# A change to a kernel

A Trainium2 kernel in raw Bass. Each change is traced through the code before it is run; then its result is given, and at the end why.

## The inputs

From the reference program:

~~~python
D_MODEL = 1024
BATCH = 1
SEQ = 512
DEPTH = 1
SSD_EXPAND = 2
D_SSD = SSD_EXPAND * D_MODEL
SSD_HEADDIM = 64
SSD_HEADS = D_SSD // SSD_HEADDIM
SSD_GROUPS = 8
SSD_STATE = 128
SSD_CONV = 4
SSD_CHUNK = 128
D_XBC = D_SSD + 2 * SSD_GROUPS * SSD_STATE
POOL_WINDOWS = (2, 4, 8, 16)
POOL_GROUPS = len(POOL_WINDOWS)
D_POOL = D_MODEL
POOL_GDIM = D_POOL // POOL_GROUPS
N_BRANCHES = 2
SPLIT_OFFSETS = (D_SSD, D_SSD + D_XBC, D_SSD + D_XBC + SSD_HEADS, D_SSD + D_XBC + SSD_HEADS + D_POOL)
D_IN_PROJ = D_SSD + D_XBC + SSD_HEADS + D_POOL + N_BRANCHES * D_MODEL
N_EXPERTS = 64
TOP_K = 8
N_EXPERT_GROUPS = 8
EXPERTS_PER_GROUP = N_EXPERTS // N_EXPERT_GROUPS
TOPK_GROUPS = 4
D_EXPERT = 256
D_SHARED = 256
ROUTED_SCALE = 2.5
MOE_BLOCK = 128
N_ADA = 6
EPS = 1e-6
DEPTH_2 = 2
N_A = DEPTH_2 // 2
N_B = DEPTH_2 - N_A
PLE_DIM = 256
RWKV_HEAD = 64
RWKV_HEADS = D_MODEL // RWKV_HEAD
DECAY_LORA = 64
ICLR_LORA = 64
GN_EPS = 64e-5
DIFF_HEAD = 64
ROPE_DIMS = DIFF_HEAD // 4
def setup_inputs(seed=0):
    out = dict(first_inputs(seed))
    for name, value in second_inputs(seed + 1).items():
        if name != "x":
            out[name + "_2"] = value
    return out
def setup_inputs(seed=0):
    import zlib
    import numpy as np
    out = dict(_drawn_inputs(seed))
    spreads = {}
    factors = {'D_skip': 3.647,
     'ssd_norm_g': 2.738,
     'pool_scale': 2.736,
     'norm_post_2': 3.162,
     'a_lnx_g_2': 3.975,
     'a_lnx_b_2': 2.958,
     'kv_norm_2': 3.965,
     'b_subln_2': 7.096,
     'ple_norm_2': 3.332}
    for name, (base, spread) in spreads.items():
        noise = np.random.default_rng([zlib.crc32(name.encode()), seed]).standard_normal(out[name].shape)
        drawn = base * np.exp(spread * noise) if base else spread * noise
        out[name] = jnp.asarray(drawn.astype(out[name].dtype))
    for name, factor in factors.items():
        out[name] = (out[name] * factor).astype(out[name].dtype)
    return out
~~~

## The kernel

This version passes the check below. Parts that the changes do not touch are left out, as marked.

~~~python
import numpy as np
import concourse.bass as bass
from concourse import mybir
F32 = mybir.dt.float32
I32 = mybir.dt.int32
ALU = mybir.AluOpType
ACT = mybir.ActivationFunctionType
AX = mybir.AxisListType
ds = bass.ds
P, T, D, KD, NT = 128, 512, 1024, 8, 4
HEAD = 64
E_ALL, F_E = 64, 256
EXTRA = 31
ROUTED_SCALE = 2.5
LAM_INIT = 0.8 - 0.6 * float(np.exp(-0.3))
R_, K_, V_, G_, W_, A_ = range(6)
WITH_MORE, ALONE = 8, 32
class Signal:
    def __init__(self, nc, book, name, by=1, first=0):
        self.sem, self.book, self.name, self.by, self.n = nc.alloc_semaphore(name), book, name, by, 0
        self.known = book.setdefault(name, {})
        self.named = {}
    def tick(self, *key):
        self.n += self.by
        if key:
            assert key not in self.named, (self.name, key)
            self.named[key] = self.n
        return self.sem, self.by
    def at(self, *key):
        if key not in self.named and key not in self.known:
            self.book.setdefault("unknown", set()).add((self.name, key))
        return self.sem, self.named.get(key, self.known.get(key, 1))
    def now(self):
        return self.sem, self.n
    def all(self):
        return self.sem, self.known.get("all", 1)
    def close(self):
        self.known.clear()
        self.known.update(self.named)
        self.known["all"] = self.n
class Steps:
    def __init__(self, K, name):
        make = lambda e: K.new_signal(f"{name}_{e}", 1)
        self.pe, self.act, self.dve, self.pool = make("products"), make("activations"), make("vectors"), make("pool")
FIRST = 4096
class Turns(Signal):
    first = FIRST
    def at(self, key, i):
        return self.sem, self.first + self.named.get((key,), self.known.get((key,), self.by)) + i * self.known.get("all", self.by)
    def now(self, i):
        return self.sem, self.first + self.n + i * self.known.get("all", self.by)
class TurnSteps:
    def __init__(self, K):
        self.pe, self.act, self.dve = K.new_turns("turn_products", 1), K.new_turns("turn_activations", 1), K.new_turns("turn_vectors", 1)
def const_table():
    parts, cols = [], {}
    def put(name, a):
        a = np.asarray(a, np.float32)
        cols[name] = (sum(x.shape[1] for x in parts), a.shape[1])
        parts.append(a)
    r, c = np.arange(P)[:, None], np.arange(P)[None, :]
    t = np.arange(T)
# ... lines 63 to 68 stand in the diff
    put("eye64", rr == c64)
    put("neg_up16", -1.0 * ((rr < c64) & (rr // 16 == c64 // 16)))
    put("neg_low16", -1.0 * ((rr > c64) & (rr // 16 == c64 // 16)))
    for b in (16, 32):
        put(f"neg_off{b}", -1.0 * ((rr // (2 * b) == c64 // (2 * b)) & (rr // b > c64 // b)))
    put("up64", rr < c64)
    put("upeq64", rr <= c64)
    put("future", np.where(c > r, -1e30, 0.0))
    put("before", r < c)
    put("slot_row", np.broadcast_to(np.arange(192), (P, 192)))
    turn = np.zeros((P, P))
    for comp in (0, 64):
        for j in range(8):
            turn[comp + 8 + j, comp + j] = -1.0
            turn[comp + j, comp + 8 + j] = 1.0
    put("turn", turn)
    g = np.arange(8)
    put("before8", wide * (g[None, :] < g[:, None]).reshape(1, 64))
    put("expert_row", wide * np.arange(64)[None, :])
    put("token_and_one", np.stack([r[:, 0] + P * (i // 2) if i % 2 == 0 else r[:, 0] * 0 + 1 for i in range(8)], 1))
    put("spare_row", T + r + 0 * c[:, 0:2])
    put("number", r)
    rank = np.arange(64)[None, :]
    put("room", wide * np.where(rank < WITH_MORE, 192, np.where(rank < ALONE, P, 64)))
    small = sum(x.shape[1] for x in parts)
    put("scan128", wide * (t % 128 != 0)[None, :])
    put("scan64", wide * (t % 64 != 0)[None, :])
    for w in (2, 4, 8, 16):
        put(f"inv{w}", wide * (1.0 / np.minimum(t + 1, w))[None, :])
    inv = np.float32(500000.0) ** (-np.arange(0, 16, 2, dtype=np.float32) / np.float32(16))
    ang = t.astype(np.float32)[:, None] * inv[None, :]
    cos, sin = np.ones((P, T)), np.zeros((P, T))
    for comp in (0, 64):
        for j in range(8):
            for half in (0, 8):
                cos[comp + half + j] = np.cos(ang[:, j])
# ... lines 105 to 112 stand in the diff
           ("a_k_k_2", 8), ("a_k_a_2", 8), ("a_lnx_g_2", 8), ("a_lnx_b_2", 8), ("a_r_k_2", 8), ("dt_bias", 1),
           ("A_log", 1))
VEC_AT = {name: sum(n for _, n in VECTORS[:i]) for i, (name, _) in enumerate(VECTORS)}
VEC_COLS = sum(n for _, n in VECTORS)
class Weights:
    N = 6
    def __init__(self, K):
        self.K, self.next = K, 0
        self.slots = [K.sb(f"weights{n}", [P, 2048]) for n in range(self.N)]
        self.arrived = [K.new_signal(f"weights{n}_arrived") for n in range(self.N)]
        self.last = K.book.setdefault("weights_last", {})
    def take(self, n):
        self.next += n
        return self.next - n
    def tile(self, i, rows, cols):
        return self.slots[i % self.N][:, 0:rows * cols].rearrange("p (k n) -> p k n", n=cols)
    def tick(self, i):
        return self.arrived[i % self.N].tick(i)
    def here(self, i):
        return self.arrived[i % self.N].at(i)
    def left(self, i, signal):
        self.last[i] = signal.name
        return signal.tick("w", i)
    def gone(self, i):
        signal = next((s for s in self.K.signals if s.name == self.last.get(i - self.N)), self.arrived[0])
        return signal.at("w", i - self.N)
class Kernel:
    def __init__(self, nc, book):
        self.nc, self.book, self.signals = nc, book, []
        self.psum = nc.alloc_psum_tensor("psum_all", [P, 8, 512], F32)
        self.held = [None] * 8
        self.W = Weights(self)
        self.consts = self.sb("const_cols", [P, CONST_SMALL])
        self.vec = self.sb("vector_cols", [P, VEC_COLS])
        self.h = self.sb("h", [P, KD, T])
        self.u = self.sb("u", [P, KD, T])
        self.sq = [self.sb(f"sq{n}", [P, T]) for n in range(2)]
        self.rstd = self.sb("rstd", [P, T])
        self.mod = self.sb("mod", [P, 48])
        self.c_act = self.sb("c_act", [P, KD])
        self.ada = [self.sb(f"ada_sums{n}", [P, 256]) for n in range(2)]
        self.stat = self.sb("stat", [P, 64])
        self.eps, self.logs, self.log_at = self.stat[:, 24:28], self.stat[:, 40:60], 0
# ... lines 156 to 158 left out
    def sb(self, name, shape, dt=F32):
        return self.nc.alloc_sbuf_tensor(name, shape, dt)
    def new_signal(self, name, by=16):
        s = Signal(self.nc, self.book, name, by)
        self.signals.append(s)
        return s
    def new_turns(self, name, by=16, first=FIRST):
        s = Turns(self.nc, self.book, name, by)
        s.first = first
        if first:
            self.nc.sync.sem_inc(s.sem, first)
        self.signals.append(s)
        return s
    def carve(self, *shape):
        n = int(np.prod(shape))
# ... lines 174 to 176 left out
        if len(shape) == 2:
            return a.rearrange("p (a b) -> p a b", b=shape[1])
        if len(shape) == 3:
            return a.rearrange("p (a b c) -> p a b c", b=shape[1], c=shape[2])
        return a
    def c(self, name):
        a, n = CONST_COLS[name]
        return self.consts[:, a:a + n]
# ... lines 185 to 187 left out
    def bank(self, b, signal, *key):
        if self.held[b] is not None:
            s, k = self.held[b]
            self.nc.tensor.wait_ge(*s.at(*k))
        self.held[b] = signal, key
        return self.psum[:, b, :]
def load(K, i, view):
    if i >= K.W.N:
        K.nc.sync.wait_ge(*K.W.gone(i))
    K.nc.sync.dma_start(K.W.slots[i % K.W.N][:, 0:view.shape[-1]], view).then_inc(*K.W.tick(i))
def two_tiles(K, i, rows, n):
    return K.W.slots[i % K.W.N][:, 0:2 * rows * n].rearrange("p (a k n) -> p a k n", a=2, k=rows)
def products(pe, out, terms):
    for n, (lhsT, rhs) in enumerate(terms):
        last = pe.matmul(out, lhsT, rhs, start=n == 0, stop=n == len(terms) - 1)
    return last
def column_terms(w, j, src, rows=KD):
    return [(w[:, k, j * P:(j + 1) * P], src[:, k, :]) for k in range(rows)]
def transposes(K, pairs):
    for out, a in pairs:
        last = K.nc.tensor.transpose(out, a, K.c("ident")[0:a.shape[0], 0:a.shape[0]])
    return last
def tile(a, t):
    return a[:, t * P:(t + 1) * P]
def pe_sum(K, q, name, k):
    pe = K.nc.tensor
    if k == 0:
        K.bank(7, q.act, name, "ln")
    pe.wait_ge(*q.act.at(name, "square", k))
    pe.matmul(K.psum[:, 7, :], K.c("ones"), K.sq[k % 2][:, :], start=k == 0, stop=k == KD - 1) \
        .then_inc(*q.pe.tick(name, "sum", k))
def act_square(K, q, name, k, src):
    act = K.nc.scalar
    if k >= 2:
        act.wait_ge(*q.pe.at(name, "sum", k - 2))
    act.activation(K.sq[k % 2][:, :], src, ACT.Square, scale=D ** -0.5).then_inc(*q.act.tick(name, "square", k))
def act_rstd(K, q, name):
    act = K.nc.scalar
    act.wait_ge(*K.eps_here)
    act.activation(K.logs[:, K.log_at:K.log_at + 1], K.eps[:, 0:1], ACT.Ln, bias=K.eps[:, 0:1]).then_inc(*q.act.tick())
    K.log_at += 1
    act.wait_ge(*q.pe.at(name, "sum", KD - 1))
    act.activation(K.rstd[:, :], K.psum[:, 7, :], ACT.Ln, bias=K.eps[:, 0:1]).then_inc(*q.act.tick(name, "ln"))
    act.wait_ge(*q.act.now())
    act.activation(K.rstd[:, :], K.rstd[:, :], ACT.Exp, scale=-0.5).then_inc(*q.act.tick(name, "rstd"))
def start_sp(K, A, w0):
    for s in range(8):
        load(K, w0 + s, A["t_ada"][s])
def start_act(K, A, q):
    act = K.nc.scalar
    act.dma_start(K.vec[:, :], A["vectors"]).then_inc(*K.vec_in.tick("all_in"))
# ... lines 239 to 245 stand in the diff
        act.wait_ge(*K.x_in[k // 2].at("in"))
        act_square(K, q, "mix", k, K.h[:, k, :])
    K.eps_here = q.dve.at("eps")
    act_rstd(K, q, "mix")
def dve_ada(K, q, s, i, after=None):
    dve, acc, w = K.nc.vector, K.ada[s % 2], K.W.tile(i, KD, 256)
    if after is not None:
        dve.wait_ge(*after)
    dve.wait_ge(*K.W.here(i))
    dve.tensor_scalar(acc[:, :], w[:, 0, :], K.c_act[:, 0:1], None, ALU.mult).then_inc(*q.dve.tick())
    for k in range(1, KD):
        dve.wait_ge(*q.dve.now())
        dve.scalar_tensor_tensor(acc[:, :], w[:, k, :], K.c_act[:, k:k + 1], acc[:, :], ALU.mult, ALU.add) \
            .then_inc(*(q.dve.tick() if k < KD - 1 else K.W.left(i, q.dve)))
def pe_ada(K, q, s, i, col):
    pe, acc = K.nc.tensor, K.ada[s % 2]
    pe.wait_ge(*q.dve.at("w", i))
# ... lines 263 to 285 stand in the diff
        .then_inc(*q.dve.tick("mod"))
    modulated_dve(K, q, "norm_mix_g", 8)
def modulated_dve(K, q, gain, scale_at):
    dve, g = K.nc.vector, K.stat[:, 0:KD]
    dve.wait_ge(*q.dve.now())
    dve.tensor_scalar(g, K.mod[:, scale_at:scale_at + KD], 1.0, None, ALU.add).then_inc(*q.dve.tick())
    dve.wait_ge(*q.dve.now())
    dve.tensor_tensor(g, g, K.col(gain, 0, KD), ALU.mult).then_inc(*q.dve.tick())
    for k in range(KD):
        if k == 0:
            dve.wait_ge(*q.dve.now())
        dve.scalar_tensor_tensor(K.u[:, k, :], K.h[:, k, :], g[:, k:k + 1], K.rstd[:, :], ALU.mult, ALU.mult) \
            .then_inc(*q.dve.tick(gain, "scaled", k))
def modulated_act(K, q, gain, shift_at):
    act = K.nc.scalar
    for k in range(KD):
        act.wait_ge(*q.dve.at(gain, "scaled", k))
        act.activation(K.u[:, k, :], K.u[:, k, :], ACT.Identity, bias=K.mod[:, shift_at + k:shift_at + k + 1]) \
            .then_inc(*q.act.tick("u", k))
class Ssd:
    def __init__(self, K):
        self.y = K.carve(16, T)
        self.headq, self.cdb = K.carve(4, NT, 32), K.carve(NT, 32)
        self.Dsk = K.carve(32)
        self.pre = [K.carve(T + 3) for _ in range(2)]
        self.post = [K.carve(4, T) for _ in range(2)]
        self.zs = [K.carve(NT, 256) for _ in range(2)]
        self.xs_tok, self.xdt, self.xdec = K.carve(NT, 256), K.carve(NT, 256), K.carve(NT, 256)
        self.B_tok, self.CB, self.prev = K.carve(NT, P), K.carve(NT, P), K.carve(NT, 256)
        self.ss, self.nss = K.carve(NT), K.carve(NT)
        at = K.big_at
        self.W, self.cs_all = K.carve(4, NT, P), K.carve(4, T)
        self.ytok, self.t1 = K.carve(NT, 256), K.carve(NT, 256)
        self.rows = K.big[0:32, at:at + 12 * T].rearrange("p (a b) -> p a b", b=T)
        self.scan = self.CB.rearrange("p a b -> p (a b)")
    def hq(self, a, g):
        return self.headq[:, a, :, 4 * g:4 * g + 4]
def decay_pe(K, X, q, qu, w):
    pe = K.nc.tensor
    wt = K.W.tile(w, KD, 32)
    pe.wait_ge(*K.W.here(w))
    K.bank(4, q.dve, "x")
    for k in range(KD):
        pe.wait_ge(*qu.act.at("u", k))
        ins = pe.matmul(K.psum[0:32, 4, :], wt[:, k, :], K.u[:, k, :], start=k == 0, stop=k == KD - 1)
    ins.then_inc(*K.W.left(w, q.pe))
def decay_pe_late(K, X, q):
# ... lines 333 to 335 left out
    pe.matmul(K.psum[:, 5, 0:P], K.c("ones")[0:32, :], X.rows[:, 11, 0:P], start=True, stop=True) \
# ... lines 337 to 341 left out
def decay_act(K, A, X, q):
    act = K.nc.scalar
    ax, e, cs, e1, dd = (X.rows[:, n, :] for n in (1, 2, 7, 8, 9))
    act.dma_start(X.scan, A["shape_consts"][:, CONST_COLS["scan128"][0]:CONST_COLS["scan128"][0] + T]) \
        .then_inc(*K.scan_in.tick("all_in"))
    act.dma_start(X.Dsk, A["D_skip"][0].partition_broadcast(P)).then_inc(*K.dskip_in.tick("all_in"))
# ... lines 348 to 350 left out
def decay_act_late(K, X, q):
# ... lines 352 to 354 left out
    act.dma_start(K.cs_dram, cs).then_inc(*K.cs_out.tick("all_in"))
# ... lines 356 to 358 left out
def decay_dve(K, X, q, w):
    dve = K.nc.vector
    x, ax, e, z, z2, acc, dt, cs, e1, dd, tmp = (X.rows[:, n, :] for n in range(11))
    A = K.stat[0:32, 18:19]
# ... lines 363 to 382 left out
    dve.tensor_scalar(acc, z2, 1.0 / 17, 1.0 / 15, ALU.mult, ALU.add).then_inc(*q.dve.tick())
    for d in (13, 11, 9, 7, 5, 3, 1):
        dve.wait_ge(*q.dve.now())
        dve.tensor_tensor(acc, acc, z2, ALU.mult).then_inc(*q.dve.tick())
        dve.wait_ge(*q.dve.now())
        dve.tensor_scalar(acc, acc, 1.0 / d, None, ALU.add).then_inc(*q.dve.tick())
    dve.wait_ge(*q.dve.now())
    dve.tensor_tensor(acc, acc, z, ALU.mult).then_inc(*q.dve.tick())
    dve.tensor_scalar(tmp, x, 0.0, None, ALU.max).then_inc(*q.dve.tick())
    dve.wait_ge(*q.dve.now())
    dve.scalar_tensor_tensor(dt, acc, 2.0, tmp, ALU.mult, ALU.add).then_inc(*q.dve.tick())
# ... lines 394 to 396 left out
    dve.wait_ge(*K.scan_in.at("all_in"))
# ... lines 398 to 416 left out
def ssd_sp(K, A, X, q, qd, w0):
# ... lines 418 to 424 left out
    for g in range(8):
        if g == 0:
            sp.wait_ge(*K.cs_out.at("all_in"))
# ... lines 428 to 430 left out
        sp.dma_start(X.cs_all, K.cs_dram[4 * g:4 * g + 4, :].partition_broadcast(P)).then_inc(*K.cs_in.tick(g))
        if g + 2 < 8:
            weights(g + 2)
def pe_conv_column(K, X, q, g, j, w0):
# ... lines 435 to 440 left out
    pe.wait_ge(*K.W.here(i))
    products(pe, K.psum[:, j % 2, :], column_terms(wt, n, K.u)) \
        .then_inc(*(K.W.left(i, q.pe) if j in (1, 3) else q.pe.tick("P", g, j)))
def conv_event(K, q, g, j, w0):
    return q.pe.at("w", w0 + 3 * g + (j - 1) // 2) if j in (1, 3) else q.pe.at("P", g, j)
def ssd_pe(K, X, q, it, w0):
# ... lines 447 to 490 left out
    if f < 8:
        pe_conv_column(K, X, q, f, 3, w0)
        wz = K.W.tile(w0 + 3 * f + 2, KD, 256)
        pe.wait_ge(*K.W.here(w0 + 3 * f + 2))
        for i in range(2):
# ... lines 496 to 499 left out
            ins.then_inc(*(q.pe.tick("Z", f, 0) if i == 0 else K.W.left(w0 + 3 * f + 2, q.pe)))
# ... lines 501 to 571 left out
def ssd_dve(K, X, q, it):
    dve, b, f = K.nc.vector, it, it + 1
    if b >= 0:
        by_head = lambda a: X.hq(a, b).unsqueeze(3).to_broadcast([P, NT, 4, 64])
# ... lines 576 to 580 left out
        dve.tensor_tensor(X.CB, K.psum[:, 7, :].rearrange("p (c l) -> p c l", l=P),
                          K.c("upper").unsqueeze(1).to_broadcast([P, NT, P]), ALU.mult).then_inc(*q.dve.tick("CB", b))
        dve.wait_ge(*K.cs_in.at(b))
        for r in range(4):
            dve.tensor_tensor(X.W[:, r], X.cs_all[:, r, :].rearrange("p (c l) -> p c l", l=P),
                              X.hq(1, b)[:, :, r].unsqueeze(2).to_broadcast([P, NT, P]), ALU.subtract) \
# ... lines 587 to 592 left out
    if b >= 0:
# ... lines 594 to 600 left out
        for c in (1, 2):
            dve.wait_ge(*q.dve.now())
            dve.tensor_tensor(h4(X.prev[:, c + 1, :]), h4(X.prev[:, c, :]),
                              X.cdb[:, c, 4 * b:4 * b + 4].unsqueeze(2).to_broadcast([P, 4, 64]), ALU.mult) \
# ... lines 605 to 612 left out
    if b >= 0:
        merge = lambda a: a.rearrange("p a b -> p (a b)")
        for i in range(2):
            two = slice(2 * i, 2 * i + 2)
            dve.wait_ge(*q.pe.at("Y", b, i))
            dve.tensor_tensor(heads(X.t1[:, two, :]), K.psum[:, 4 + i, :].rearrange("p (c h d) -> p c h d", c=2, d=64),
                              X.hq(2, b)[:, two, :].unsqueeze(3).to_broadcast([P, 2, 4, 64]), ALU.mult) \
# ... lines 620 to 623 left out
        for c in range(NT):
            dve.tensor_tensor(h4(X.ytok[:, c, :]), h4(X.xs_tok[:, c, :]),
                              X.Dsk[:, 4 * b:4 * b + 4].unsqueeze(2).to_broadcast([P, 4, 64]), ALU.mult) \
# ... lines 627 to 637 left out
        dve.tensor_tensor(X.ytok, X.ytok, X.nss.unsqueeze(2).to_broadcast([P, NT, 256]), ALU.mult) \
# ... lines 639 to 654 left out
def pool_pe(K, X, q, w0):
    pe = K.nc.tensor
    def project(gi):
        w = K.W.tile(w0 + 2 * gi, KD, 256)
        pe.wait_ge(*K.W.here(w0 + 2 * gi))
        for j in range(2):
            b = (2 * gi + j) % 4
            K.bank(b, q.act, "x", gi, j)
            products(pe, K.psum[:, b, :], column_terms(w, j, K.u)) \
                .then_inc(*(q.pe.tick("x", gi, 0) if j == 0 else K.W.left(w0 + 2 * gi, q.pe)))
    def mix(gi):
        w = K.W.tile(w0 + 2 * gi + 1, 2, 256)
        pe.wait_ge(*K.W.here(w0 + 2 * gi + 1))
        for j in range(2):
# ... lines 669 to 671 left out
            products(pe, K.psum[:, b, :], column_terms(w, j, X.pooled[gi % 2], 2)) \
                .then_inc(*(q.pe.tick("mixed", gi, 0) if j == 0 else K.W.left(w0 + 2 * gi + 1, q.pe)))
    project(0)
    project(1)
    mix(0)
    project(2)
    mix(1)
    project(3)
    mix(2)
    mix(3)
def pool_act(K, A, X, q, before, w0):
# ... lines 683 to 685 left out
    for n, win in enumerate(X.WINDOWS):
        at = CONST_COLS[f"inv{win}"][0]
        act.dma_start(X.inv[n], A["shape_consts"][:, at:at + T]).then_inc(*K.inv_in.tick(n))
# ... lines 689 to 743 left out
def combine_pe(K, Y, X, q, before, w0):
    pe = K.nc.tensor
    K.bank(6, q.dve, "mod")
    for j in range(KD):
        w = w0 + 5 * j
        wg = two_tiles(K, w, KD, P)
        for i in range(2):
            pe.wait_ge(*K.W.here(w))
            K.bank(i, q.act, "gate", j, i)
            products(pe, K.psum[:, i, :], column_terms(wg[:, i], 0, K.u)) \
                .then_inc(*(q.pe.tick("gate", j) if i == 0 else K.W.left(w, q.pe)))
        if j == 0:
            pe.wait_ge(*before.act.all())
        pe.wait_ge(*K.W.here(w + 1))
        K.bank(2, q.dve, "ssd", j)
        products(pe, K.psum[:, 2, :], column_terms(K.W.tile(w + 1, 16, P), 0, Y, 16)).then_inc(*K.W.left(w + 1, q.pe))
        pe.wait_ge(*K.W.here(w + 2))
        K.bank(3, q.dve, "pool", j)
        products(pe, K.psum[:, 3, :], column_terms(K.W.tile(w + 2, KD, P), 0, X.mixed)).then_inc(*K.W.left(w + 2, q.pe))
        for n in range(2):
            pe_ada(K, q, 8 + 2 * j + n, w + 3 + n, 2 * (2 * j + n))
# ... lines 765 to 772 left out
def combine_dve(K, X, q, w0):
    dve = K.nc.vector
    for j in range(KD):
        w, gate = w0 + 5 * j, X.gate[j % 2]
        for n in range(2):
            dve_ada(K, q, 8 + 2 * j + n, w + 3 + n, q.pe.at("ada", 6 + 2 * j + n) if j else None)
# ... lines 779 to 784 left out
    dve.wait_ge(*q.pe.at("ada", 23))
    dve.tensor_tensor(K.mod[:, 16:48], K.psum[:, 6, 0:32], K.col("b_ada", 16, 32), ALU.add).then_inc(*q.dve.tick("mod"))
# ... lines 787 to 789 left out
def residual_pe(K, X, q, before, w0):
    pe = K.nc.tensor
    pe.wait_ge(*before.dve.at("merged", KD - 1))
    for j in range(KD):
        w = w0 + j // 2
        if j % 2 == 0:
            pe.wait_ge(*K.W.here(w))
        K.bank(j % 4, q.dve, "h", j)
        products(pe, K.psum[:, j % 4, :], column_terms(K.W.tile(w, KD, 256), j % 2, X.merged)) \
            .then_inc(*(q.pe.tick("out", j) if j % 2 == 0 else K.W.left(w, q.pe)))
        if j:
            pe_sum(K, q, "ffn", j - 1)
    pe_sum(K, q, "ffn", KD - 1)
def residual_dve(K, q, before, w0):
    dve = K.nc.vector
    dve.wait_ge(*before.dve.at("mod"))
    for j in range(KD):
        dve.wait_ge(*(q.pe.at("out", j) if j % 2 == 0 else q.pe.at("w", w0 + j // 2)))
        dve.scalar_tensor_tensor(K.h[:, j, :], K.psum[:, j % 4, :], K.mod[:, 16 + j:17 + j], K.h[:, j, :],
# ... lines 809 to 830 left out
class Moe:
# ... lines 832 to 855 left out
    def part(self, r, n, rows, cols):
        return self.ring[(LOAD_OF[r] + n) % self.RING][:, 0:rows * cols].rearrange("p (k n) -> p k n", n=cols)
# ... lines 858 to 884 left out
        for half in range(2):
# ... lines 886 to 889 left out
def router_pe(K, X, q, qu, w):
    pe, wt = K.nc.tensor, K.W.tile(w, KD, E_ALL)
    pe.wait_ge(*qu.act.at("u", KD - 1))
    pe.wait_ge(*K.W.here(w))
    K.bank(4, q.act, "score")
    for t in range(NT):
        ins = products(pe, K.psum[:, 4, t * E_ALL:(t + 1) * E_ALL], [(tile(K.u[:, k, :], t), wt[:, k, :]) for k in range(KD)])
    ins.then_inc(*K.W.left(w, q.pe))
def router_act(K, A, X, q, before, w):
# ... lines 899 to 901 left out
    act.dma_start(X.bias, A["router_bias"][0].partition_broadcast(P)).then_inc(*K.bias_in.tick("all_in"))
# ... lines 903 to 906 left out
        for half in range(2):
# ... lines 908 to 910 left out
def router_dve(K, X, q, before):
# ... lines 912 to 922 left out
    dve.wait_ge(*K.bias_in.at("all_in"))
    tt(X.choice, X.score, X.bias.unsqueeze(1).to_broadcast([P, NT, E_ALL]), ALU.add).then_inc(*q.dve.tick())
# ... lines 925 to 930 left out
    other = X.gs.unsqueeze(2).to_broadcast([P, NT, G, G])
    this = X.gs.unsqueeze(3).to_broadcast([P, NT, G, G])
# ... lines 933 to 948 left out
    wide = lambda a: merge(a).unsqueeze(2).to_broadcast([P, NT * G, 8])
# ... lines 950 to 969 left out
    tt(X.score, X.score, X.total.unsqueeze(2).to_broadcast([P, NT, E_ALL]), ALU.mult).then_inc(*q.dve.tick("weighted"))
def count_pe(K, X, q):
# ... lines 972 to 974 left out
    products(pe, K.psum[0:E_ALL, 6, 0:1], [(X.chosen[:, t, :], K.c("ones")[:, 0:1]) for t in range(NT)])
    products(pe, K.psum[0:E_ALL, 6, E_ALL:2 * E_ALL], [(K.c("ones")[:, 0:E_ALL], X.chosen[:, t, :]) for t in range(NT)]) \
# ... lines 977 to 999 left out
def sort_pe(K, X, q):
# ... lines 1001 to 1005 left out
    pe.matmul(K.psum[:, 6, 256:256 + E_ALL], K.c("number")[e, 0:1].to_broadcast([E_ALL, P]), X.swap[e], start=True, stop=True) \
# ... lines 1007 to 1009 left out
        ins = pe.matmul(K.psum[:, 5, t * E_ALL:(t + 1) * E_ALL], tile(X.chosenT, t), X.swap[e], start=True, stop=True)
    ins.then_inc(*q.pe.tick("mine"))
    for t in range(NT):
        ins = pe.matmul(K.psum[:, 6, t * E_ALL:(t + 1) * E_ALL], tile(X.scoreT, t), X.swap[e], start=True, stop=True)
# ... lines 1014 to 1023 left out
def places_pe(K, X, q):
# ... lines 1025 to 1027 left out
    for t in range(NT):
        products(pe, K.psum[:, 4, t * E_ALL:(t + 1) * E_ALL],
                 [(K.c("before"), X.mine[:, t, :])] + [(K.c("ones"), X.mine[:, i, :]) for i in range(t)])
    products(pe, K.psum[:, 4, 256:256 + E_ALL], [(K.c("ones"), X.mine[:, i, :]) for i in range(NT)]) \
# ... lines 1032 to 1042 left out
def extra_places_dve(K, X, q):
# ... lines 1044 to 1058 left out
    room = K.c("room").unsqueeze(1).to_broadcast([P, NT, E_ALL])
    tt(X.tmp4, X.pos, room, ALU.is_ge).then_inc(*q.dve.tick())
    dve.wait_ge(*q.dve.now())
    tt(X.far, X.pos, X.base.unsqueeze(1).to_broadcast([P, NT, E_ALL]), ALU.add).then_inc(*q.dve.tick())
# ... lines 1063 to 1068 left out
def select_dve(K, X, q, b):
    dve, n, (ranks, first) = K.nc.vector, b % 2, BLOCKS[b]
# ... lines 1071 to 1074 left out
    for i, r in enumerate(ranks):
        dve.tensor_tensor(X.sel[n][:, :, m * i:m * i + m], K.c("slot_row")[:, first:first + m].unsqueeze(1).to_broadcast([P, NT, m]),
                          X.pos[:, :, r:r + 1].to_broadcast([P, NT, m]), ALU.is_equal).then_inc(*q.dve.tick())
# ... lines 1078 to 1083 left out
    ins = products(pe, K.psum[:, 7, 0:4], [(X.sel[n][:, t, :], X.rhs[n][:, t, :]) for t in range(NT)])
    if two:
        ins = products(pe, K.psum[0:HEAD, 7, 4:6], [(X.sel[n][:, t, HEAD:P], X.rhs[n][:, t, 0:2]) for t in range(NT)])
    ins.then_inc(*q.pe.tick("list", b))
def list_dve(K, X, q, b):
    dve, info, rows, two = K.nc.vector, X.info[b % X.TURN], K.rows[b % X.TURN], len(BLOCKS[b][0]) == 2
# ... lines 1090 to 1092 left out
    dve.tensor_copy(info[:, 0:6 if two else 3], K.psum[:, 7, 0:6 if two else 3]).then_inc(*q.dve.tick("rows", b))
# ... lines 1094 to 1103 left out
def gather_pool(K, X, q, b):
# ... lines 1105 to 1110 left out
    pool.indirect_dma_start(X.x_rows[b % X.AHEAD], None, K.u_rows,
                            bass.IndirectOffsetOnAxis(ap=K.rows[b % X.TURN][:, 1:2], axis=0),
# ... lines 1113 to 1117 left out
    for half in range(2):
# ... lines 1119 to 1125 left out
    for half in range(2):
# ... lines 1127 to 1134 left out
    pe, xT, bank = K.nc.tensor, X.xT[b % 2], b % 2
# ... lines 1136 to 1175 left out
    for half in range(2):
# ... lines 1177 to 1198 left out
def add_pool(K, X, q, e):
# ... lines 1200 to 1207 left out
    y, rows = X.y[e % 2], K.rows[e % X.TURN]
    if len(BLOCKS[e][0]) == 1:
        pool.indirect_dma_start(K.total_rows, bass.IndirectOffsetOnAxis(ap=rows[:, 1:2], axis=0), y, None,
                                compute_op=ALU.add).then_inc(*K.added.tick(e))
        return
    pool.indirect_dma_start(K.total_rows, bass.IndirectOffsetOnAxis(ap=rows[0:HEAD, 1:2], axis=0), y[0:HEAD], None,
                            compute_op=ALU.add).then_inc(*K.added.tick(e, "first"))
    pool.wait_ge(*K.added.at(e, "first"))
    pool.indirect_dma_start(K.total_rows, bass.IndirectOffsetOnAxis(ap=rows[0:HEAD, 2:3], axis=0), y[HEAD:P], None,
                            compute_op=ALU.add).then_inc(*K.added.tick(e))
def moe_pe(K, X, q, qu, w0):
# ... lines 1219 to 1222 left out
    pe.wait_ge(*K.W.here(w0 + 1))
    pe.wait_ge(*K.W.here(w0 + 2))
    for t in range(NT):
        K.bank(t, q.dve, "shared hid", t)
        products(pe, K.psum[:, t, 0:F_E], [(tile(K.u[:, k, :], t), wg[:, k, :]) for k in range(KD)]) \
            .then_inc(*(q.pe.tick() if t < NT - 1 else K.W.left(w0 + 1, q.pe)))
        products(pe, K.psum[:, t, F_E:2 * F_E], [(tile(K.u[:, k, :], t), wu[:, k, :]) for k in range(KD)]) \
            .then_inc(*(q.pe.tick("shared up", t) if t < NT - 1 else K.W.left(w0 + 2, q.pe)))
    count_pe(K, X, q)
    pe.wait_ge(*K.W.here(w0 + 3))
    for t in range(NT):
# ... lines 1234 to 1242 left out
        for half in range(2):
            b = 2 * (t % 2) + half
            K.bank(b, q.act, "shared y", t, half)
            products(pe, K.psum[:, b, :], [(X.hidT[t % 2][:, j, :], wd[:, j, half * 512:half * 512 + 512]) for j in range(2)]) \
                .then_inc(*(q.pe.tick("shared y", t, half) if (t, half) != (NT - 1, 1) else K.W.left(w0 + 3, q.pe)))
# ... lines 1248 to 1271 left out
        for half in range(2):
# ... lines 1273 to 1330 left out
def extra_dve_choose(K, X, q, i):
# ... lines 1332 to 1344 left out
    tt(X.tmp4, X.far, X.hot.unsqueeze(1).to_broadcast([P, NT, E_ALL]), ALU.mult).then_inc(*q.dve.tick())
# ... lines 1346 to 1348 left out
    tt(X.tmp4, X.weight, X.hot.unsqueeze(1).to_broadcast([P, NT, E_ALL]), ALU.mult).then_inc(*q.dve.tick())
# ... lines 1350 to 1353 left out
    tt(X.sel[0], K.c("slot_row")[:, 0:P].unsqueeze(1).to_broadcast([P, NT, P]), X.gx.unsqueeze(2).to_broadcast([P, NT, P]),
# ... lines 1355 to 1357 left out
    dve, info, rows = K.nc.vector, X.info[0], K.rows[0]
# ... lines 1359 to 1376 left out
def extra_pe(K, X, q, i):
    pe, x, xT, s = K.nc.tensor, X.x_rows[0], X.xT[0], K.W.slots
    tiles = lambda n, rows, cols: s[n][:, 0:rows * cols].rearrange("p (k n) -> p k n", n=cols)
# ... lines 1380 to 1382 left out
    for half in range(2):
# ... lines 1384 to 1396 left out
    for half in range(2):
        ins = products(pe, K.psum[:, 2 + half, :],
                       [(X.hidT[0][:, j, :], tiles(2, 2, D)[:, j, half * 512:half * 512 + 512]) for j in range(2)])
# ... lines 1400 to 1402 left out
    for half in range(2):
# ... lines 1404 to 1410 left out
def extra_pool(K, X, q, i):
    pool, rows = K.nc.gpsimd, K.rows[0]
    pool.wait_ge(*q.dve.at("rows", i))
    pool.sem_inc(K.waits_alone, 1)
    pool.indirect_dma_start(X.x_rows[0], None, K.u_rows, bass.IndirectOffsetOnAxis(ap=rows[:, 0:1], axis=0)) \
# ... lines 1416 to 1420 left out
    pool.indirect_dma_start(K.total_rows, bass.IndirectOffsetOnAxis(ap=rows[:, 1:2], axis=0), X.y[0], None,
# ... lines 1422 to 1453 left out
def join_pe(K, q, w0):
    pe = K.nc.tensor
    for t in range(NT):
        rows = K.W.tile(w0 + t, 1, D)[:, 0, :]
        pe.wait_ge(*K.W.here(w0 + t))
        for half in range(2):
            b = (2 * t + half) % 4
            K.bank(b, q.dve, "scaled", t, half)
            transposes(K, [(tile(K.psum[:, b, :], j), rows[:, (4 * half + j) * P:(4 * half + j + 1) * P]) for j in range(4)]) \
                .then_inc(*(q.pe.tick("row", t) if half == 0 else K.W.left(w0 + t, q.pe)))
    for name in ("final", "pre"):
        for k in range(KD):
            pe_sum(K, q, name, k)
def join_dve(K, q, w0):
    dve = K.nc.vector
    for t in range(NT):
        for half in range(2):
# ... lines 1471 to 1473 left out
            dve.tensor_tensor(s4, K.psum[:, (2 * t + half) % 4, :].rearrange("p (a b) -> p a b", b=P),
                              K.mod[:, 40 + 4 * half:44 + 4 * half].unsqueeze(2).to_broadcast([P, 4, P]), ALU.mult) \
# ... lines 1476 to 1494 left out
class Inputs:
    def __init__(self, K):
        self.dx = K.carve(KD, T)
        self.mix = [K.carve(KD, T) for _ in range(2)]
        self.out = [K.carve(T) for _ in range(4)]
        self.small = [K.carve(T) for _ in range(2)]
# ... lines 1501 to 1509 left out
def inputs_pe(K, X, q, w0):
    pe = K.nc.tensor
    for c in range(4):
        for j in range(KD):
            w, b = w0 + 4 * c + j // 2, j % 4
            if j % 2 == 0:
                pe.wait_ge(*K.W.here(w))
            K.bank(b, q.act, "out", c, j)
            for k in range(KD):
                if j == 0:
                    pe.wait_ge(*q.dve.at("mix", c, k))
                ins = pe.matmul(K.psum[:, b, :], K.W.tile(w, KD, 256)[:, k, j % 2 * P:(j % 2 + 1) * P], X.mix[c % 2][:, k, :],
                                start=k == 0, stop=k == KD - 1)
            ins.then_inc(*(q.pe.tick("out", c, j) if j % 2 == 0 else K.W.left(w, q.pe)))
    for n, c in enumerate((W_, A_)):
        w = w0 + 16 + 2 * n
        pe.wait_ge(*K.W.here(w))
        K.bank(4 + n, q.act, "small", c)
        pe.wait_ge(*q.dve.at("mix", c, KD - 1))
        products(pe, K.psum[0:HEAD, 4 + n, :], [(K.W.tile(w, KD, HEAD)[:, k, :], X.mix[c % 2][:, k, :]) for k in range(KD)]) \
            .then_inc(*K.W.left(w, q.pe))
    for n, c in enumerate((W_, A_)):
        w = w0 + 17 + 2 * n
        pe.wait_ge(*K.W.here(w))
        pe.wait_ge(*q.act.at("small", c))
        for j in range(KD):
            b = j % 4
            K.bank(b, q.act, "out", c, j)
            pe.matmul(K.psum[:, b, :], K.W.slots[w % K.W.N][0:HEAD, j * P:(j + 1) * P], small_of(X, n),
                      start=True, stop=True) \
                .then_inc(*(q.pe.tick("out", c, j) if j < KD - 1 else K.W.left(w, q.pe)))
def small_of(X, n):
    return X.small[n][0:HEAD, :]
def inputs_act(K, X, q, w0, scratch):
# ... lines 1544 to 1557 left out
    for n, (c, func) in enumerate(((W_, ACT.Tanh), (A_, ACT.Copy))):
        act.wait_ge(*q.pe.at("w", w0 + 16 + 2 * n))
        act.activation(small_of(X, n), K.psum[0:HEAD, 4 + n, :], func).then_inc(*q.act.tick("small", c))
# ... lines 1561 to 1566 left out
def inputs_dve(K, X, q, before, w0):
# ... lines 1568 to 1577 left out
    for c in range(6):
        if c in (2, 3, 4, 5):
            dve.wait_ge(*(q.pe.at("w", w0 + 4 * (c - 2) + 3)))
        for k in range(KD):
            dve.scalar_tensor_tensor(X.mix[c % 2][:, k, :], X.dx[:, k, :], K.col("a_mu_2", c * KD + k), K.u[:, k, :],
                                     ALU.mult, ALU.add).then_inc(*q.dve.tick("mix", c, k))
class Pairs:
    def __init__(self, K):
        self.ins, self.gate = [K.carve(5, T) for _ in range(2)], [K.carve(T) for _ in range(2)]
# ... lines 1587 to 1589 left out
        self.be, self.ka, self.TaT = K.carve(T), K.carve(T), K.carve(T)
# ... lines 1591 to 1603 left out
SLOW = float(np.exp(-0.5))
# ... lines 1605 to 1652 left out
    K.nc.tensor.wait_ge(*q.dve.at("be", p))
# ... lines 1654 to 1728 left out
def T16_pe(K, X, q, p):
# ... lines 1730 to 1732 left out
    blocks_pe(K, q, p, "T16", X.X, K.c("eye64").unsqueeze(1).to_broadcast([P, 8, HEAD]), q.act)
# ... lines 1734 to 1745 left out
def T32_pe(K, X, q, p):
# ... lines 1747 to 1749 left out
    blocks_pe(K, q, p, "T32", X.X, K.c("eye64").unsqueeze(1).to_broadcast([P, 8, HEAD]), q.act)
# ... lines 1751 to 1790 left out
    pe, rows = K.nc.tensor, half(c % 2)
# ... lines 1792 to 1799 left out
        ins = pe.matmul(K.psum[rows, 4 + h, HEAD:P], al_rh(X, p, c)[half(h), 1, :], X.St[half(h), :], start=True, stop=True)
# ... lines 1801 to 1804 left out
    pe, n, rows, t = K.nc.tensor, p % 2, half(c % 2), c // 2
# ... lines 1806 to 1813 left out
        ins = pe.matmul(K.psum[half(h), 6, 0:HEAD], X.kat[n][rows, 2 * t + h, :], X.vt[n][rows, 2 * t + h, :], start=False, stop=True)
# ... lines 1815 to 2143 left out
def mask_dve(K, X, q, p, name, key, dst, mask, part=None):
# ... lines 2145 to 2150 left out
    dve.tensor_tensor(heads_first(dst), src, K.c(mask).unsqueeze(1).unsqueeze(1).to_broadcast([P, 2, NT, HEAD]), ALU.mult) \
# ... lines 2152 to 2194 left out
def start_X_dve(K, X, q, p):
# ... lines 2196 to 2202 left out
    dve.tensor_tensor(X.X, X.M, K.c("eye64").unsqueeze(1).to_broadcast([P, 8, HEAD]), ALU.add).then_inc(*q.dve.tick("X start", p))
# ... lines 2204 to 2223 left out
    dve, rows, t = K.nc.vector, half(c % 2), c // 2
# ... lines 2225 to 2234 left out
    dve, rows, t = K.nc.vector, half(c % 2), c // 2
# ... lines 2236 to 2321 left out
    dve.tensor_tensor(X.be, X.be, X.En, ALU.mult).then_inc(*q.dve.tick("be", p))
# ... lines 2323 to 2486 left out
def after_pe(K, X, q, src, ready, w0, more):
    pe = K.nc.tensor
    pe.wait_ge(*ready)
    for j in range(KD):
        w = w0 + j // 2
        if j % 2 == 0:
            pe.wait_ge(*K.W.here(w))
        K.bank(j % 2, q.act, "out", j)
        products(pe, K.psum[:, j % 2, :], column_terms(K.W.tile(w, KD, 256), j % 2, src)) \
            .then_inc(*(q.pe.tick("out", j) if j % 2 == 0 else K.W.left(w, q.pe)))
        if j:
            pe_sum(K, q, "post", j - 1)
    pe_sum(K, q, "post", KD - 1)
    wp = K.W.tile(w0 + 4, 2, D)
    pe.wait_ge(*K.W.here(w0 + 4))
    pe.wait_ge(*K.pT_in.at(w0))
    def embed(j):
        K.bank(2 + j % 5, q.dve, "gated", j)
        products(pe, K.psum[:, 2 + j % 5, :], column_terms(wp, j, X.pT, 2)) \
            .then_inc(*(q.pe.tick("embed", j) if j < KD - 1 else K.W.left(w0 + 4, q.pe)))
# ... lines 2507 to 2509 left out
    for j in range(KD):
        w = w0 + 5 + j // 2
        if j % 2 == 0:
            pe.wait_ge(*K.W.here(w))
# ... lines 2514 to 2519 left out
        ins.then_inc(*(q.pe.tick("gate", j) if j % 2 == 0 else K.W.left(w, q.pe)))
        if j + 3 < KD:
            embed(j + 3)
        if j:
            pe_sum(K, q, "ple", j - 1)
    pe_sum(K, q, "ple", KD - 1)
    if more:
        for k in range(KD):
            pe_sum(K, q, "pre", k)
# ... lines 2529 to 2595 left out
        b, rows = 2 * (qb % 2) + c, slice(HEAD * c, HEAD * c + HEAD)
# ... lines 2597 to 2611 left out
def head_norm_pe(K, X, q, h):
    K.nc.tensor.wait_ge(*q.act.at("o2", h))
    K.bank(5, q.act, "o mean", h)
    K.nc.tensor.matmul(K.psum[:, 5, :], K.c("ones"), X.sq, start=True, stop=True).then_inc(*q.pe.tick("o mean", h))
# ... lines 2616 to 2620 left out
        ins = pe.matmul(K.psum[:, b, :], w[:, i, :], src[:, i, :], start=i == 0, stop=i == KD - 1)
# ... lines 2622 to 2628 left out
        ins = products(K.nc.tensor, tile(K.psum[:, 7, :], t), [(tile(X.hk[:, i, :], t), w[:, i, :]) for i in range(KD)])
    return ins
def attention_pe(K, X, q, s, w0):
# ... lines 2632 to 2637 left out
    if front:
        pe.wait_ge(*K.W.here(w0 + 2 * f))
# ... lines 2640 to 2651 left out
    if front:
        pe.wait_ge(*K.W.here(w0 + 2 * f + 1))
# ... lines 2654 to 2666 left out
    if front:
        project_pe(K, q, f, "gate", 7, wq[:, 1], K.u, 1).then_inc(*K.W.left(w0 + 2 * f, q.pe))
# ... lines 2669 to 2677 left out
    if front:
        values_pe(K, X, q, f, wk[:, 1], (2, 3)).then_inc(*K.W.left(w0 + 2 * f + 1, q.pe))
# ... lines 2680 to 2791 left out
def attention_start_act(K, A, X, q, before):
# ... lines 2793 to 2795 left out
    for n, (dst, name) in enumerate(((X.cos, "cos"), (X.sin, "sin"))):
        at = CONST_COLS[name][0]
        act.dma_start(dst, A["shape_consts"][:, at:at + T]).then_inc(*K.rope_in.tick(n))
# ... lines 2799 to 2806 left out
    for dst, name, at in ((K.u, "norm_pre_2", KD), (X.hk, "kv_norm_2", 0)):
# ... lines 2808 to 2822 left out
def first_mixer(K, A):
# ... lines 2824 to 2829 left out
    K.nc.scalar.wait_ge(*q0.dve.at("mod"))
# ... lines 2831 to 2838 left out
    K.nc.vector.wait_ge(*K.dskip_in.at("all_in"))
    for it in range(-1, 8):
# ... lines 2841 to 2847 left out
    K.big_at = 16 * T
# ... lines 2849 to 2867 left out
    K.big_at = 0
# ... lines 2869 to 2882 left out
def recurrence(K, A, before):
    q, qp = Steps(K, "rin"), Steps(K, "pair")
    K.big_at = 0
    X, w = Inputs(K), K.W.take(20)
    inputs_sp(K, A, w)
    inputs_pe(K, X, q, w)
    inputs_act(K, X, q, w, K.scratch)
    inputs_dve(K, X, q, before, w)
    K.big_at = 0
    X = Pairs(K)
    for lane in (K.nc.scalar, K.nc.vector):
        for s in (q.pe, q.act, q.dve):
            lane.wait_ge(*s.all())
        for s in K.out_stored:
            lane.wait_ge(*s.all())
    at = CONST_COLS["scan64"][0]
    K.nc.scalar.dma_start(X.scan, A["shape_consts"][:, at:at + T]).then_inc(*K.scan_in.tick("scan64"))
    pair_sp(K, X, qp, q, K.scratch)
    K.nc.vector.tensor_scalar(X.one_minus, K.col("a_k_a_2", 0, KD), -1.0, 1.0, ALU.mult, ALU.add).then_inc(*qp.dve.tick("one minus"))
    for s in range(KD + 3):
        pair_pe(K, X, qp, s)
        pair_act(K, X, qp, s)
        pair_dve(K, X, qp, s)
    for s in (qp.pe, qp.act, qp.dve):
        K.nc.sync.wait_ge(*s.all())
    return qp
def after(K, A, n, w_out, src, ready, before, more):
    q, X, w = Steps(K, f"after{n}"), After(K), K.W.take(9)
    after_sp(K, A, n, w_out, w)
    after_pe(K, X, q, src, ready, w, more)
    after_act(K, A, X, n, q, (before.pe, before.act, before.dve), w, more)
    after_dve(K, X, n, q, w, more)
    return q
def attend(K, A, before):
    q = Steps(K, "att")
    K.big_at = 0
    X, w = Attention(K), K.W.take(16)
    attention_sp(K, A, w)
    attention_start_act(K, A, X, q, before)
    attention_start_dve(K, X, q, before)
    for s in range(-1, KD + 1):
        attention_pe(K, X, q, s, w)
        attention_act(K, A, X, q, s, w)
        attention_dve(K, X, q, s, w)
    return q, X
def build_program(nc, A, out, book):
    K = Kernel(nc, book)
    K.vec_in, K.consts_in, K.cs_out, K.cs_in = (K.new_signal(n) for n in ("vec_in", "consts_in", "cs_out", "cs_in"))
    K.x_in = [K.new_signal(f"x_in{n}") for n in range(4)]
    K.scan_in, K.dskip_in, K.inv_in, K.bias_in = (K.new_signal(n) for n in ("scan_in", "dskip_in", "inv_in", "bias_in"))
    K.u_stored, K.added = K.new_signal("u_stored"), K.new_signal("rows_added")
    K.shared_stored = [K.new_signal(f"shared_stored{n}") for n in range(2)]
    K.gathered = [K.new_signal(f"gathered{n}") for n in range(Moe.AHEAD)]
    K.out_stored = [K.new_signal(f"out_stored{n}") for n in range(4)]
    K.ins_in = [K.new_signal(f"pair_in{n}") for n in range(2)]
    K.gate_in = [K.new_signal(f"pair_gate_in{n}") for n in range(2)]
    K.pT_in, K.rope_in, K.lambda_in, K.stored = (K.new_signal(n) for n in ("pT_in", "rope_in", "lambda_in", "h_stored"))
    K.turn_gathered, K.turn_added = K.new_turns("turn_gathered", 16, 0), K.new_turns("turn_added", 16, 0)
    K.turn_weights = [K.new_turns(f"turn_weights{n}") for n in range(3)]
    K.turns_over, K.waits_alone = nc.alloc_semaphore("turns_over"), nc.alloc_semaphore("waits_alone")
    K.expert_in = [K.new_signal(f"expert_in{n}") for n in range(Moe.RING)]
    K.rows = [K.sb(f"rows{n}", [P, 3], I32) for n in range(Moe.TURN)]
    K.number = K.sb("numbers", [P, 2 + E_ALL], I32)
    K.cs_dram = nc.dram_tensor("ssd_sums", [32, T], F32, kind="Internal").ap()
    K.u_rows = nc.dram_tensor("u_rows", [T, D], F32, kind="Internal").ap()
    K.total_rows = nc.dram_tensor("total_rows", [T + P, D], F32, kind="Internal").ap()
    K.scratch = nc.dram_tensor("rwkv_inputs", [KD, P, 6, T], F32, kind="Internal").ap()
    q = first_mixer(K, A)
    q = experts(K, A, q)
    q = recurrence(K, A, q)
    K.big_at = 0
    q = after(K, A, 0, A["t_a_out"], K.u, q.dve.at("out", KD - 1), q, True)
    q, X = attend(K, A, q)
    K.big_at = KD * T
    q = after(K, A, 1, A["t_b_out"], X.o, q.dve.at("o", KD - 1), q, False)
    for k in range(0, KD, 2):
        nc.sync.wait_ge(*q.dve.at("h ple", k + 1))
        nc.sync.dma_start(out[:, k:k + 2, :], K.h[:, k:k + 2, :]).then_inc(*K.stored.tick(k))
    nc.sync.wait_ge(*K.stored.at(KD - 2))
    for s in K.signals:
        s.close()
    return book
def kernel(**inputs):
    import concourse.bacc as bacc
    from concourse.bass_utils import run_bass_kernel_spmd
    a32 = {name: np.asarray(value, np.float32) for name, value in inputs.items()}
    def tiles(w, cols):
        k, n = w.shape
        return w.reshape(k // P, P, n // cols, cols).transpose(2, 1, 0, 3).reshape(n // cols, P, -1)
    def pairs(w1, w2):
        return np.concatenate([tiles(w1, P), tiles(w2, P)], axis=2)
    def experts(gate, up, down):
        one = lambda a, b, c: np.concatenate([tiles(a, F_E)[0], tiles(b, F_E)[0], tiles(c, D)[0]], axis=1)
        return np.concatenate([one(*e) for e in zip(gate, up, down)])
    w_in = a32["w_in"][0]
    columns = []
    for name, n in VECTORS:
        a = a32[name].reshape(-1)
        columns.append(np.pad(a, (0, n * P - a.size)).reshape(n, P).T)
    by_channel = lambda a: a.reshape(T, -1, P).transpose(2, 1, 0)
    arrays = {
        "vectors": np.concatenate(columns, axis=1), "shape_consts": CONSTS, "x_t": by_channel(a32["x"][0]),
        "p_t": np.stack([by_channel(a32["p_2"][n, 0]) for n in range(2)]),
# ... lines 2986 to 2988 left out
        "t_pool": np.concatenate([tiles(w, 256) for w in a32["pool_w"][0]]), "t_br_ssd": tiles(a32["w_br_ssd"][0], P),
# ... lines 2990 to 2993 left out
        "t_rkvg": np.concatenate([tiles(w, 256) for w in a32["a_w_in_2"][0]]),
        "t_small": np.concatenate([tiles(a32[n][0], HEAD) for n in ("a_w1_2", "a_a1_2")]),
        "t_a_out": tiles(a32["a_w_out_2"][0], 256), "t_b_out": tiles(a32["b_w_out_2"][0], 256),
        "t_ple": np.concatenate([tiles(w, D) for w in a32["ple_w_2"]]),
        "t_ple_gate": np.concatenate([tiles(w, 256) for w in a32["ple_gate_2"]]),
# ... lines 2999 to 3003 left out
    arrays = {name: np.ascontiguousarray(a) for name, a in arrays.items()}
    book = {}
    for turn in range(2):
        nc = bacc.Bacc("TRN2", target_bir_lowering=False, num_devices=1)
        A = {name.removeprefix("in_"): nc.dram_tensor(name, a.shape, F32, kind="ExternalInput").ap()
# ... lines 3009 to 3012 left out
    return np.ascontiguousarray(r.results[0]["out_h"].transpose(2, 1, 0).reshape(1, T, D))
~~~

## The check

Each version is built for the chip and then run in the instruction-level simulator with its race detector on. The run must end, and the outputs must be finite and agree with the reference within bounds. A version can fail by a data race, a semaphore race, a deadlock, NaN or inf, wrong values, a read of memory that it has not written, or a refusal by the build. The simulator fills memory that was never written with NaN and refuses most reads of bytes that still belong to an earlier tile. The race detector takes semaphore waits and drains, with what follows from them, as order. Queue order serves between TensorE's matmuls and transposes, except in the row-tile case below; on another engine it does not order a compute instruction's write after an earlier compute instruction's read, whatever the distance. It also counts as data races, when nothing orders them, two engines on one PSUM bank and 32-partition quadrant, reads included; two matmuls from different row tiles of one tiling mode into one bank and quadrant; and two Pool instructions in which different Q7 cores both read or both write the same 16 partitions, the cores being counted from each operand's start partition. A wait on an engine's compute instruction covers its earlier compute instructions. Most reads of SBUF or PSUM bytes last written under another tensor's name are refused, padding included.

## Change 1, to the kernel above

~~~diff
--- before.py
+++ after.py
@@ -63,6 +63,7 @@
     wide = np.ones((P, 1))
     put("ident", r == c)
     put("ones", np.ones((P, P)))
+    first = sum(x.shape[1] for x in parts)
     put("upper", r <= c)
     put("same_head", r // 64 == c // 64)
     rr, c64 = r % 64, np.arange(64)[None, :]
@@ -105,8 +106,8 @@
                 sin[comp + half + j] = np.sin(ang[:, j])
     put("cos", cos)
     put("sin", sin)
-    return np.concatenate(parts, axis=1), cols, small
-CONSTS, CONST_COLS, CONST_SMALL = const_table()
+    return np.concatenate(parts, axis=1), cols, first, small
+CONSTS, CONST_COLS, FIRST_CONSTS, CONST_SMALL = const_table()
 VECTORS = (("conv_w", 128), ("conv_b", 32), ("ssd_norm_g", 16), ("b_ada", 48), ("c", 8), ("norm_mix_g", 8),
            ("norm_ffn_g", 8), ("final_norm_g", 8), ("pool_scale", 8), ("a_mu_2", 48), ("norm_pre_2", 16),
            ("norm_post_2", 16), ("ple_norm_2", 16), ("kv_norm_2", 8), ("b_subln_2", 1), ("a_w0_2", 8), ("a_a0_2", 8),
@@ -239,7 +240,9 @@
     for k in range(0, KD, 2):
         act.dma_start(K.h[:, k:k + 2, :], A["x_t"][:, k:k + 2, :]).then_inc(*K.x_in[k // 2].tick("in"))
         if k == 0:
-            act.dma_start(K.consts[:, :], A["shape_consts"][:, 0:CONST_SMALL]).then_inc(*K.consts_in.tick("all_in"))
+            act.dma_start(K.consts[:, 0:FIRST_CONSTS], A["shape_consts"][:, 0:FIRST_CONSTS]).then_inc(*K.consts_in.tick("first"))
+    act.dma_start(K.consts[:, FIRST_CONSTS:CONST_SMALL], A["shape_consts"][:, FIRST_CONSTS:CONST_SMALL]) \
+        .then_inc(*K.consts_in.tick("all_in"))
     act.wait_ge(*K.vec_in.at("all_in"))
     act.activation(K.c_act[:, :], K.col("c", 0, KD), ACT.Silu).then_inc(*q.act.tick("c"))
     for k in range(KD):
@@ -263,23 +266,49 @@
     pe.matmul(K.psum[:, 6, col:col + 1], acc[:, 0:P], K.c("ones")[:, 0:1], start=True, stop=True)
     pe.matmul(K.psum[:, 6, col + 1:col + 2], acc[:, P:2 * P], K.c("ones")[:, 0:1], start=True, stop=True) \
         .then_inc(*q.pe.tick("ada", s))
+def pe_ada_rows(K, q, s, i):
+    pe, w, b = K.nc.tensor, K.W.tile(i, KD, 256), 4 + s % 2
+    K.bank(b, q.dve, "rows", s)
+    pe.wait_ge(*K.W.here(i))
+    for k in range(KD):
+        at = 32 * (k % 4)
+        ins = pe.matmul(K.psum[at:at + 32, b, 0:256], K.c_act[:, k:k + 1].to_broadcast([P, 32]), w[:, k, :],
+                        start=k < 4, stop=k >= 4)
+    ins.then_inc(*K.W.left(i, q.pe))
+def dve_ada_rows(K, q, s, i):
+    dve = K.nc.vector
+    if s >= 2:
+        dve.wait_ge(*q.pe.at("ada", s - 2))
+    dve.wait_ge(*q.pe.at("w", i))
+    dve.tensor_scalar(K.ada[s % 2][:, :], K.psum[:, 4 + s % 2, 0:256], 1.0 / 32, None, ALU.mult).then_inc(*q.dve.tick("rows", s))
+def pe_ada_sum(K, q, s):
+    pe, acc = K.nc.tensor, K.ada[s % 2]
+    pe.wait_ge(*q.dve.at("rows", s))
+    for half in range(2):
+        ins = pe.matmul(K.psum[:, 6, 2 * s + half:2 * s + half + 1], acc[:, half * P:half * P + P], K.c("ones")[:, 0:1],
+                        start=True, stop=True)
+    ins.then_inc(*q.pe.tick("ada", s))
 def start_pe(K, A, q, w0):
     pe = K.nc.tensor
+    pe.wait_ge(*q.act.at("c"))
+    for s in range(2):
+        pe_ada_rows(K, q, s, w0 + s)
+    pe.wait_ge(*K.consts_in.at("first"))
+    K.bank(6, q.dve, "mod")
+    for s in range(2, 8):
+        for k in range(8) if s == 6 else ():
+            pe_sum(K, q, "mix", k)
+        pe_ada_sum(K, q, s - 2)
+        pe_ada_rows(K, q, s, w0 + s)
+    for s in (6, 7):
+        pe_ada_sum(K, q, s)
     pe.wait_ge(*K.consts_in.at("all_in"))
-    K.bank(6, q.dve, "mod")
-    for s in range(2):
-        pe_ada(K, q, s, w0 + s, 2 * s)
-    for k in range(KD):
-        pe_sum(K, q, "mix", k)
-    for s in range(2, 8):
-        pe_ada(K, q, s, w0 + s, 2 * s)
 def start_dve(K, A, q, w0):
     dve = K.nc.vector
     for n, eps in enumerate((1e-6, 64e-5, 1e-5, 1e-36)):
         dve.memset(K.eps[:, n:n + 1], eps).then_inc(*q.dve.tick(*(("eps",) if n == 3 else ())))
-    dve.wait_ge(*q.act.at("c"))
     for s in range(8):
-        dve_ada(K, q, s, w0 + s, q.pe.at("ada", s - 2) if s >= 2 else None)
+        dve_ada_rows(K, q, s, w0 + s)
     K.nc.vector.wait_ge(*q.act.at("mix", "rstd"))
     dve.wait_ge(*q.pe.at("ada", 7))
     dve.tensor_tensor(K.mod[:, 0:16], K.psum[:, 6, 0:16], K.col("b_ada", 0, 16), ALU.add) \
~~~

### Trace

1. The diff, hunk by hunk.
 - `const_table`: `first` is taken after `ident` and `ones`, so `FIRST_CONSTS` = 128 + 128 = 256. The function now returns four values, unpacked into four names.
 - `start_act`: the load of `K.consts` is split in two. Columns 0:256 tick `K.consts_in` under `"first"` after the first x piece. Columns 256:CONST_SMALL tick the same `K.consts_in` under `"all_in"` after the last x piece.
 - `pe_ada_rows`: PE writes PSUM banks 4 and 5 in four 32-partition blocks, reading `K.c_act` and the weight slots.
 - `dve_ada_rows`: DVE copies those banks, times 1/32, into `K.ada[s % 2]`.
 - `pe_ada_sum`: PE reduces `K.ada` over partitions into bank 6, columns 2s and 2s+1.
 - `start_pe`: new order, with waits on `"c"`, `"first"` and, at the end, `"all_in"`.
 - `start_dve`: drops the wait on `"c"` and calls `dve_ada_rows`.

2. Constant split. Columns 0:256 and 256:CONST_SMALL are disjoint and cover the tile, so every column is written. `Signal(... by=16)` makes `tick("first")` return value 16 and `tick("all_in")` value 32. The keys differ, so the assertion in `tick` holds.

3. Does `pe.wait_ge(*K.consts_in.at("first"))` identify the first DMA? It is a wait for at least 16. ACT issues, in order, vectors, x piece 0, the 256-column constants, x pieces 1 to 3, then the remaining constants. No ACT wait stands between the two constant loads: the first wait printed is `act.wait_ge(*K.vec_in.at("all_in"))`, after both. The x pieces tick other semaphores. So two DMAs can be in flight with +16 each on the one semaphore.
 The Trainium skill's DMA page says that completion is not FIFO per issuing engine, and that two in-flight DMAs sharing a semaphore let a wait pass on a mix of their per-engine increments. The value 16 can therefore be met by 9 increments of the first DMA and 7 of the second, for example, while part of `ones` has not landed. The passing version had a single increment of 16 on `consts_in`, so that ambiguity is new.

4. Does something else order them before PE reads `ones`? PE's earlier waits are `q.act.at("c")`, `W.here(w0)` and `W.here(w0 + 1)`. `"c"` follows only ACT's wait on `vec_in`; weight arrivals are SP's DMAs. None covers either constant load. The first reader is `pe_ada_sum(K, q, 0)`, with `K.c("ones")[:, 0:1]` as moving operand. Its wait on DVE rows 0 follows from PE and weights alone. `pe_sum` at s = 6 also reads `ones`; its wait on the squares follows from x pieces. The suspicion is not closed: the wait for 16 can be met by increments of either DMA, and the read of `ones` depends on it. The later wait for 32 is full and sound, but stands after all those reads.

5. Tile arithmetic in `pe_ada_rows`. For k = 0 the output is partitions 0:32, k = 1 32:64, k = 3 96:128; k = 4 returns to 0:32 with `start=False`, k = 7 to 96:128. Each quadrant gets one starting matmul and one adding matmul. The Trainium skill's PSUM page clears bits per bank and written quadrant, so k = 1's start does not clear quadrant 0. All use K = 128, so no two row tiles are involved. Starts at 0, 32, 64 and 96 are valid column tiles. The stationary operand is `[P, 32]` by broadcast, the same form as `K.c("number")[e, 0:1].to_broadcast([E_ALL, P])`. Width 256 fp32 fits half a bank.

6. Values. Each row of quadrant j holds the contraction for k = j and j + 4. Summing 128 rows counts each 32 times, and `1.0 / 32` undoes it exactly. `pe_ada_sum` yields 128 outputs per half, in columns 2s and 2s+1 as before. The values agree apart from rounding order.

7. Buffers and banks. s = 0 and 1 fill banks 4 and 5. At loop s = 2, `pe_ada_sum` waits DVE rows 0, writes bank 6 columns 0 and 1, then `K.bank(4, ...)` waits rows 0 before rows 2 overwrite it. DVE rows 2 waits `"ada"` 0 before rewriting `ada[0]`, then `"w"` for slot 2. At s = 7 the pair is sum 5 and rows 7; then sums 6 and 7 follow. DVE reads banks 4 and 5 only behind `q.pe.at("w", i)`, and PE re-enters behind `"rows"`. `decay_pe` takes bank 4 through `K.bank`, so it waits rows 6. DVE reads bank 6 only after `"ada"` 7. These all close.

8. Deadlock? Loads 0 to 5 need no wait. Load 6 waits for PE's release of slot 0, which comes from `pe_ada_rows(0)`, before any later need. `W.left` records `q.pe`, so the second build's `gone` finds the right signal. ACT squares beyond two wait for PE sums at s = 6; PE gets there without needing more than `"c"` from ACT. DVE waits for rstd only after its eight copies. No cycle appears.

9. Removed waits. DVE's wait on `"c"` also covered `K.vec` for `b_ada`. DVE still waits for `"mix", "rstd"`, an ACT instruction issued after ACT's `vec_in` wait and after Silu, so both are covered. `combine_dve` rewrites `ada[0]` with no wait at j = 0, but DVE has waited `"ada"` 7, which covers sums 6 and 7. DVE's `upper` read in `ssd_dve` multiplies PSUM bank 7; the wait before it stands in left-out lines 576 to 580. PE's scores come after its `"all_in"` wait at the end of `start_pe`.

10. Weighing. The ada rewrite holds in values, banks and slots. The fault is `consts_in`: two unordered 16-increments and a wait for 16 in between. It is present on every schedule as an ambiguous wait, and the unordered read of `ones` is its consequence. The forecast is a semaphore race on `consts_in`, with a data race on `ones` as the second candidate.

Verdict before the run: it fails with a semaphore race (chance of passing: 7 in 100).

### Result

The version failed with a semaphore race.

~~~text
SemaphoreRace: PE (I-119) waits for semaphore $107 consts_in >= 16, which can be met by Activation (I-64) (incremented it to 16) and also by Activation (I-68) (incremented it to 32): on hardware the wait may pass after either.
~~~

## Trying a fix

Step 3 found this fault. In the message, PE (I-119) is the wait for `"first"`, `consts_in` >= 16; Activation (I-64) is the 256-column load and Activation (I-68) the load of the remaining columns. ACT must wait for `"first"` before issuing the latter; `"all_in"`, at 32, then still covers both.

~~~diff
--- before.py
+++ after.py
@@ -242,4 +242,5 @@
         if k == 0:
             act.dma_start(K.consts[:, 0:FIRST_CONSTS], A["shape_consts"][:, 0:FIRST_CONSTS]).then_inc(*K.consts_in.tick("first"))
+    act.wait_ge(*K.consts_in.at("first"))
     act.dma_start(K.consts[:, FIRST_CONSTS:CONST_SMALL], A["shape_consts"][:, FIRST_CONSTS:CONST_SMALL]) \
         .then_inc(*K.consts_in.tick("all_in"))
~~~

The second load starts only after the first has given its full 16, so its increments come after those that PE's wait counts. PE's wait then covers `ident` and `ones`. ACT's added wait depends on its own earlier load alone, so it closes no cycle, and no semaphore or buffer is added. The remaining risk is a second fault in the new bank 4 and 5 traffic or in a left-out reader of the constants; the trace found those orders sound. Chance of passing: 88 in 100.

The patched version passed the check.

The run confirms that with ACT's wait the count of 16 belongs to the 256-column load; the patched version was not run on a chip. It cures the fault but adds more order than needed: Silu, whose `"c"` PE awaits, now stands behind the first constant load, and the two constant loads no longer overlap. So "ACT must wait" is too strong: a separate signal for the 256-column load, made in `build_program`, would also remove this ambiguity. With it, a reader in the left-out lines may count on `"all_in"` to cover both loads.

## Why change 1 failed

The deciding rule is in the message and on the Trainium skill's DMA page: completion is not FIFO per issuing engine, and two DMAs in flight on one semaphore can fill a count before the earlier one has landed. Before the change `consts_in` had one increment, so its wait was unambiguous.

A chip would be exposed too. The page reports stale data from such sharing on trn2; this kernel was not run there.

The trace in hindsight. The forecast was right, and steps 3 and 4 decided it.

One detail of step 2 is false: `tick` returns `self.sem, self.by`, so both calls return an increment of 16, and 16 and 32 are the totals kept in `named` that `at` returns. The forecast does not depend on it. The open doubt in step 10, semaphore race or data race on `ones`, is settled: the message names the semaphore. Step 9 left the wait before the `upper` read to omitted lines 576 to 580, so that point rests on lines not printed, and the fix's "the trace found those orders sound" is too strong for left-out readers of the constants. The patched version keeps the quadrant matmuls, the 1/32 scaling and the bank rotation that steps 5 to 7 cleared, which fits those steps.

To carry over. When several DMAs tick one semaphore, as after a load is split in two, look at each wait for less than the total. Every increment that the wait does not count must be ordered after the wait, or after the increments that the wait counts. If it is ordered after neither, the count does not show that the earlier DMA has landed.
